# A change to a kernel

A Trainium2 kernel in Tile. Each change is traced through the code before it is run; then its result is given, and at the end why.

## The inputs

From the reference program:

~~~python
D_MODEL = 1024
BATCH = 1
SEQ = 2048
DEPTH = 1
GRID_W = 64
CTX_LEN = 256
HG_DIM = 128
HG_WIDTH = D_MODEL // 2
HG_HEADS = HG_WIDTH // HG_DIM
MLP_WIDTH = D_MODEL - HG_WIDTH
MLP_HEADS = 4
MLP_DIM = MLP_WIDTH // MLP_HEADS
MLP_CHUNK = 128
SCAN_CHUNK = 32
MIX_WIDTH = HG_WIDTH + MLP_WIDTH
PROJ_WIDTH = 5 * HG_WIDTH + 2 * MLP_WIDTH
D_FF = 2816
CONV_W = 3
EPS = 1e-6
kernel_name = "hybrid_hgrn2_gmlp_dit_prefix"
_drawn_inputs = setup_inputs
def setup_inputs(seed: int = 0) -> dict:
    key = jax.random.key(seed)
    ks = jax.random.split(key, 22)
    nrm = jax.random.normal
    L, D, F = DEPTH, D_MODEL, D_FF
    return {
        "x": nrm(ks[0], (BATCH, SEQ, D), jnp.float32),
        "c": nrm(ks[1], (BATCH, D), jnp.float32),
        "ctx": nrm(ks[2], (BATCH, CTX_LEN, D), jnp.float32),
        "c_ctx": nrm(ks[3], (D,), jnp.float32),
        "w_ada": nrm(ks[4], (L, D, 6 * D), jnp.float32) * (0.5 * D ** -0.5),
        "b_ada": nrm(ks[5], (L, 6 * D), jnp.float32) * 0.02,
        "norm_mix": 1.0 + 0.1 * nrm(ks[6], (L, D), jnp.float32),
        "norm_ffn": 1.0 + 0.1 * nrm(ks[7], (L, D), jnp.float32),
        "w_in": nrm(ks[8], (L, D, PROJ_WIDTH), jnp.float32) * D ** -0.5,
        "lb_logits_fwd": nrm(ks[9], (L, HG_WIDTH), jnp.float32),
        "lb_logits_bwd": nrm(ks[10], (L, HG_WIDTH), jnp.float32),
        "hg_norm": 1.0 + 0.1 * nrm(ks[11], (L, HG_WIDTH), jnp.float32),
        "sgu_norm_g": 1.0 + 0.1 * nrm(ks[12], (L, MLP_WIDTH), jnp.float32),
        "sgu_norm_b": 0.02 * nrm(ks[13], (L, MLP_WIDTH), jnp.float32),
        "w_spatial": nrm(ks[14], (L, MLP_HEADS, MLP_CHUNK, MLP_CHUNK), jnp.float32) * MLP_CHUNK ** -0.5,
        "b_spatial": 1.0 + 0.1 * nrm(ks[15], (L, MLP_HEADS, MLP_CHUNK), jnp.float32),
        "w_out": nrm(ks[16], (L, MIX_WIDTH, D), jnp.float32) * MIX_WIDTH ** -0.5,
        "w_up": nrm(ks[17], (L, D, 2 * F), jnp.float32) * D ** -0.5,
        "conv_w": nrm(ks[18], (L, CONV_W, CONV_W, F), jnp.float32) / CONV_W,
        "conv_b": 0.02 * nrm(ks[19], (L, F), jnp.float32),
        "w_down": nrm(ks[20], (L, F, D), jnp.float32) * F ** -0.5,
        "norm_final": 1.0 + 0.1 * nrm(ks[21], (D,), jnp.float32),
    }
def setup_inputs(seed=0):
    import zlib
    import numpy as np
    out = dict(_drawn_inputs(seed))
    spreads = {}
    factors = {'ctx': 200.0,
     'c_ctx': 123.725,
     'hg_norm': 3.737,
     'sgu_norm_g': 3.804,
     'sgu_norm_b': 25.181,
     'b_spatial': 3.641,
     'conv_b': 8.0}
    for name, (base, spread) in spreads.items():
        noise = np.random.default_rng([zlib.crc32(name.encode()), seed]).standard_normal(out[name].shape)
        drawn = base * np.exp(spread * noise) if base else spread * noise
        out[name] = __import__('jax').numpy.asarray(drawn.astype(out[name].dtype))
    for name, factor in factors.items():
        out[name] = (out[name] * factor).astype(out[name].dtype)
    return out
~~~

## The kernel

This version passes the check below. Parts that the changes do not touch are left out, as marked.

~~~python
from contextlib import ExitStack, nullcontext
import numpy as np
import concourse.bass as bass
from concourse import mybir
from concourse.masks import make_identity
from concourse._compat import with_exitstack
F32 = mybir.dt.float32
F32R = mybir.dt.float32r
BF16 = mybir.dt.bfloat16
U8 = mybir.dt.uint8
AF = mybir.ActivationFunctionType
ALU = mybir.AluOpType
# ... lines 13 to 18 stand in the diff
TH = SEQ // 2
NCH = TH // P
CTX = 256
HW = 512
NH = 4
FF = 2816
NF = FF // P
GW = 64
RH = TH // GW
EPS = 1e-6
LV = [1, 2, 4, 8, 16, 32, 64]
AL = 512
LATE = (5, 6, 7)
LAST = (4, 6, 5, 7)
def level_masks():
    i = np.arange(P)
    m = []
    for b in LV:
        same = (i[:, None] // (2 * b)) == (i[None, :] // (2 * b))
        opp = (i[:, None] // b) != (i[None, :] // b)
        m.append(same & opp)
    m.append(np.eye(P, dtype=bool))
    return np.ascontiguousarray(np.stack(m, 1).reshape(P, 8 * P).astype(np.float32))
def view(t, off, dims):
    return bass.AP(t.tensor, t.offset + off, [list(t.ap[0])] + [list(d) for d in dims])
class Tensor:
    def __init__(self, engine):
        self.engine, self.t = engine, 0.0
    def matmul(self, out, lhsT, rhs, **kw):
# ... lines 48 to 54 stand in the diff
        return self.engine.transpose(out, in_, identity)
class Kept:
    def __init__(self, engine, pin):
        self.engine, self.pin = engine, pin
    def __getattr__(self, name):
        f = getattr(self.engine, name)
        return lambda *a, **kw: self.pin(f(*a, **kw))
@with_exitstack
def tile_trunk(ctx, tc, x, c, cx, c_ctx, w_ada, b_ada, norm_mix, norm_ffn, w_in, hg_norm, sgu_g, sgu_b,
               w_sp, b_sp, w_out, w_up, conv_w, conv_b, w_down, norm_final, masks, out):
    nc = tc.nc
    V, S, G, T = nc.vector, nc.scalar, nc.gpsimd, Tensor(nc.tensor)
    ld = nc.sync.dma_start
    st = nc.sync.dma_start
    pin = tc.keep_in_program_order
    x = x[0]
    w_ada, w_in, w_out, w_up, w_down = w_ada[0], w_in[0], w_out[0], w_up[0], w_down[0]
    cst = ctx.enter_context(tc.tile_pool(name="cst", bufs=1))
    dr = ctx.enter_context(tc.tile_pool(name="dr", bufs=1, space=DRAM))
    ident = cst.tile([P, P], F32, name="ident")
    make_identity(nc, ident)
    ones_r = cst.tile([P, P], F32R, name="ones_r")
    nc.gpsimd.tensor_scalar(out=ones_r, in0=ident, scalar1=0.0, scalar2=1.0, op0=ALU.mult, op1=ALU.add)
    ones = ones_r.bitcast(F32)
    vec = cst.tile([P, 50], F32, name="vec")
    taps = cst.tile([P, 9 * NF], F32, name="taps")
    mhalf = cst.tile([P, 8], F32, name="mhalf")
    G.memset(mhalf, -0.5)
    nmix, nffn, hgn, sgg, sgb, cvb = (vec[:, 0:8], vec[:, 8:16], vec[:, 16:20], vec[:, 20:24], vec[:, 24:28], vec[:, 28:50])
    a1 = cst.tile([P, 2, 8], F32, name="a1")
    s1 = cst.tile([P, 2, 8], F32, name="s1")
    a2 = cst.tile([P, 8], F32, name="a2")
    s2 = cst.tile([P, 8], F32, name="s2")
    cs2 = cst.tile([P, 8, 2], F32, name="cs2")
    g_d = dr.tile([2, D], F32, name="g_d")
    oT_d = [dr.tile([P, NK, TH], F32, name=f"oT{hh}") for hh in range(2)]
    xh_d = dr.tile([P, NK, TH], F32, name="xh_d")
    xl_d = dr.tile([P, NK, TH], F32, name="xl_d")
    wo_d = dr.tile([P, NK, 2, D], F32, name="wo_d")
    wd_d = [dr.tile([P, 2, D], F32, name=f"wd{j}") for j in range(NF // 2)]
    xn_d = [dr.tile([P, D], F32, name=f"xn{i}") for i in range(2 * NCH)]
    def rstd(pool, ss, n, scale, bias=EPS, keep=lambda i: i, out=None):
# ... lines 97 to 101 left out
    def split(hi, lo, raw, eng=None, keep=lambda i: i):
        keep(S.copy(hi, raw))
        (eng or G).tensor_sub(lo, raw, hi.bitcast(F32))
    def mm3(ps, lhi, llo, rhi, rlo, first, last):
        T.matmul(ps, lhi, rhi, start=first, stop=False)
        T.matmul(ps, lhi, rlo, start=False, stop=False)
        T.matmul(ps, llo, rhi, start=False, stop=last)
    class Pump:
        def __init__(self):
            self.tasks, self.soon, self.at = [], [], 0.0
        def add(self, g):
            self.tasks.append(g)
        def later(self, fn, wait):
            self.soon.append((T.t + wait, fn))
        def step(self):
            while self.tasks:
                try:
                    wait = next(self.tasks[0])
                except StopIteration:
                    self.tasks.pop(0)
                    continue
                self.at = T.t + wait
                return
        def slot(self):
            due = [fn for at, fn in self.soon if at <= T.t]
            self.soon = [e for e in self.soon if e[0] > T.t]
            for fn in due:
                fn()
            if self.tasks and T.t >= self.at:
                self.step()
        def drain(self):
            while self.tasks:
                self.step()
        def flush(self):
            while self.soon:
                todo, self.soon = self.soon, []
                for _, fn in todo:
                    fn()
    hg_q, bg_q = Pump(), Pump()
    def slot():
        hg_q.slot()
        bg_q.slot()
    es1, esh, esk, esw = ExitStack(), ExitStack(), ExitStack(), ExitStack()
    with es1:
        ps = es1.enter_context(tc.tile_pool(name="ps1", bufs=1, space=PSUM, reuse_waits="tile"))
        p1 = es1.enter_context(tc.tile_pool(name="p1", bufs=1, reuse_waits="tile"))
        pm = es1.enter_context(tc.tile_pool(name="pm", bufs=1, reuse_waits="tile"))
        pk = esk.enter_context(tc.tile_pool(name="pk", bufs=1, side="right", reuse_waits="tile"))
        ph = esh.enter_context(tc.tile_pool(name="ph", bufs=1, side="right", reuse_waits="tile"))
# ... lines 151 to 157 stand in the diff
        def bank(tag):
            return ps.tile([P, 512], F32, tag=tag, name=tag, bufs={"pj": 3, "sc": 2, "mi": 3}[tag])
        def keep_busy(n):
            t = bank("pj")
            for i in range(n):
                T.matmul(t[:, :P], ident, ident, start=True, stop=True)
        def raw_tile():
            return p1.tile([P, D], F32, tag="raw", name="raw", bufs=3)
        w_raw, w_free = {}, [0, 1]
        def load_raw(key):
            raw = raw_tile().rearrange("p (k c) -> p k c", c=P)
            ld(raw, w_in[:, key[0]:key[0] + P].rearrange("(k p) c -> p k c", p=P))
            w_raw[key] = raw
        def split_w(key, eng=V):
            if key not in w_raw:
                load_raw(key)
            raw, at = w_raw.pop(key), w_free.pop(0)
            hi = p1.tile([P, NK, P], F32R, tag=f"whi{at}", name="whi", align_bytes=AL)
            lo = p1.tile([P, NK, P], F32R, tag=f"wlo{at}", name="wlo", align_bytes=AL)
            split(hi, lo, raw, eng)
            return hi, lo, at
        def x_sums():
            return pm.tile([P, 8], F32, tag="xss", name="xss", bufs=2)
        def x_square(xs, ss, i0=0, keep=pin):
            for i, xt in enumerate(xs):
                jk = pm.tile([P, D], BF16, tag="acc", name="xjk")
                keep(S.activation(jk, xt, AF.Square, accum_out=ss[:, i0 + i:i0 + i + 1]))
        def x_scale(xs, ss, keep=pin):
            r = rstd(pm, ss[:, :len(xs)], len(xs), 1.0 / D, keep=keep)
            for i, xt in enumerate(xs):
                keep(V.tensor_scalar(out=xt, in0=xt, scalar1=r[:, i:i + 1], scalar2=None, op0=ALU.mult))
        def x_mod(pt, which, k, hi, lo, n, eng):
            fl = pm.tile([P, 512], F32, tag="sig", name="xfl", bufs=2)
            V.tensor_scalar(out=fl[:, :n], in0=pt, scalar1=a1[:, which, k:k + 1], scalar2=s1[:, which, k:k + 1],
                            op0=ALU.mult, op1=ALU.add)
            S.activation(hi, pt, AF.Identity, bias=s1[:, which, k:k + 1], scale=a1[:, which, k:k + 1])
            eng.tensor_sub(lo, fl[:, :n], hi.bitcast(F32))
        def rows_of(src, t0, n):
            return [src[(t0 + i) * P:(t0 + i + 1) * P, :] for i in range(n)]
        cc = pm.tile([P, 2, 8], F32, name="cc")
        ld(cc[:, 0, :], c[0].rearrange("(p k) -> p k", k=8))
        ld(cc[:, 1, :], c_ctx.rearrange("(p k) -> p k", k=8))
        sg = pm.tile([P, 2, 8], F32, name="sg")
        wv = w_ada.rearrange("(p k) e -> p k e", k=8)
        wts, rows, pa, nxt = {}, {}, {}, {}
        pct = [bank("mi"), bank("mi"), bank("mi"), bank("sc")]
        xc = [raw_tile() for i in range(2)]
        acc = ph.tile([P, 2, 512], F32, tag="qs", name="acc")
# ... lines 206 to 211 left out
        bc = pm.tile([P, 16], F32, name="bc")
        def ada_products(g, k0, k1):
            if k0 == 0:
                pa[g] = bank("pj")
            for k in range(k0, k1):
                T.matmul(pa[g][:2, :], cs2[:, k, :], wts[g, k // 4][:, k % 4, :], start=(k == 0), stop=(k == 7))
        def ada_rows(g, tag):
            rows[g] = pm.tile([2, 512], F32, tag=tag, name="rows", bufs=2)
            S.copy(rows[g], pa.pop(g)[:2, :])
# ... lines 221 to 229 left out
        def ada_ones(w, to, o):
            for j in range(4):
                T.matmul(to[:, o + 2 * j:o + 2 * j + 2], acc[:, w, j * P:(j + 1) * P], ones[:, :2], start=True, stop=True)
            put_ada(1, to[:, o:o + 8].rearrange("p (j u) -> p u j", u=2)[:, :1, :], w, w + 1)
        def put_ada(g, cols, w0, w1):
            sl = slice(4 * (g % 2), 4 * (g % 2) + 4)
            dst = (s1, a1)[g // 2][:, w0:w1, sl]
            V.tensor_add(dst, cols, view(bc, 4 * g, [[0, w1 - w0], [1, 4]]))
            if g > 1:
                V.tensor_mul(dst, dst, view(vec, sl.start, [[0, w1 - w0], [1, 4]]))
        chl = pk.tile([P, NK, CTX], F32R, tag="F", name="ch", align_bytes=AL)
        cll = ph.tile([P, NK, CTX], F32R, tag="Q", name="cl", align_bytes=AL)
        def ctx_mod(k):
            pt = pct[k // 2][:, (k % 2) * 256:(k % 2) * 256 + 256]
            sc, sh = a1[:, 1, k:k + 1], s1[:, 1, k:k + 1]
            fl = pm.tile([P, 512], F32, tag="sig", name="xfl", bufs=2)
            if k < 4 or k == LAST[1]:
                S.activation(fl[:, :CTX], pt, AF.Identity, bias=sh, scale=sc)
                S.copy(chl[:, k, :], fl[:, :CTX])
            else:
                S.activation(chl[:, k, :], pt, AF.Identity, bias=sh, scale=sc)
                V.tensor_scalar(out=fl[:, :CTX], in0=pt, scalar1=sc, scalar2=sh, op0=ALU.mult, op1=ALU.add)
            V.tensor_sub(cll[:, k, :], fl[:, :CTX], chl[:, k, :].bitcast(F32))
        opened = {}
        def ctx_products(c, ks):
            hi, lo, _ = nxt[c, CTX]
            pj = opened[c, CTX]
            for k in ks:
                mm3(pj[:, :CTX], hi[:, k, :], lo[:, k, :], chl[:, k, :], cll[:, k, :], k == 0, False)
        xg = [ph.tile([P, D], F32, tag=t, name="xg", bufs=2) for t in ("vt", "vt", "sgt", "sgt")]
        x_rows = [x[i * P:(i + 1) * P, :] for i in range(2 * NCH)]
        with tc.manual_schedule():
# ... lines 262 to 264 left out
            vr = pm.tile([66, P], F32, tag="gu", name="vr", bufs=2)
# ... lines 266 to 279 left out
            small = bank("sc")
# ... lines 281 to 315 left out
            for c in (0, HW):
                opened[c, CTX] = bank("pj")
# ... lines 318 to 324 left out
        def x_first(g0, xs):
            for k in range(NK):
                pt = bank("mi")
                for i in range(4):
                    pin(T.transpose(pt[:, i * P:(i + 1) * P], xs[i][:, k * P:(k + 1) * P], ident))
                sl = slice(g0 * P, g0 * P + 512)
                x_mod(pt, 0, k, xh[:, k, sl], xl[:, k, sl], 512, V)
# ... lines 332 to 334 left out
        def x_start():
            xk = [pk.tile([P, 2, D], F32, tag="K", name="xk", bufs=2, align_bytes=AL) for i in range(2)]
# ... lines 337 to 340 left out
                for i in range(2 * q, 2 * q + 2):
                    pin(ld(xs[i], x_rows[4 + i]))
                if q:
                    x_scale(xg, ss)
                yield 2.0 + 3.0 * q
            for i, w in enumerate(x_first(0, xg)):
                if i in (1, 2):
                    x_square(xs[2 * i - 2:2 * i], ss2, 2 * i - 2)
                if i == 3:
                    x_scale(xs, ss2)
                yield w
            done.add("x0a")
            yield 3.0
            yield from x_first(4, xs)
        def x_second():
            xk = pk.tile([P, 2, D], F32, tag="K", name="xk2", bufs=2, align_bytes=AL)
            sp = pk.tile([P, 4, 512], F32R, tag="K", name="sp", bufs=2, align_bytes=AL)
            xs = [xk[:, 0, :], xk[:, 1, :]]
            n = 0
            for g in range(0, NCH, 2):
                for i in range(2):
                    ld(xs[i], x_rows[NCH + g + i])
                yield 6.0
                ss = x_sums()
                x_square(xs, ss)
                x_scale(xs, ss)
                yield 6.0
                for k in range(0, NK, 2):
                    pt = bank("mi")
                    for kk in range(2):
                        for i in range(2):
                            o = kk * 256 + i * P
                            pin(T.transpose(pt[:, o:o + P], xk[:, i, (k + kk) * P:(k + kk + 1) * P], ident))
                    b = 2 * (n % 2)
                    n += 1
                    for kk in range(2):
                        sl = slice(kk * 256, kk * 256 + 256)
                        x_mod(pt[:, sl], 0, k + kk, sp[:, b, sl], sp[:, b + 1, sl], 256, V if kk else G)
                    for t, d in ((0, xh_d), (1, xl_d)):
                        st(d[:, k:k + 2, g * P:g * P + 256], sp[:, b + t, :].bitcast(F32).rearrange("p (k c) -> p k c", k=2))
                    yield 2.2
        def misc():
# ... lines 383 to 389 stand in the diff
            bsb = pm.tile([P, NH, P], F32, tag="nt", name="bsb", bufs=2)
            ld(bsb, b_sp[0:1].broadcast_to([P, NH, P]))
            yield 5.0
            pv = bank("mi")
            for h in range(NH):
                T.transpose(pv[:, h * P:(h + 1) * P], wsr[:, h, :], ident)
            V.tensor_copy(wsT, pv.rearrange("p (h q) -> p h q", q=P))
            yield 2.5
            pv = bank("mi")
            for h in range(NH):
                T.matmul(pv[:, h * P:(h + 1) * P], ones, wsT[:, h, :], start=True, stop=True)
            for h in range(NH):
                V.scalar_tensor_tensor(out=rh[:, h, :], in0=pv[:, h * P:(h + 1) * P], scalar=sgb[:, h:h + 1],
                                       in1=bsb[:, h, :], op0=ALU.mult, op1=ALU.add)
            yield 0.0
        def conv_taps():
            cw = conv_w[0].rearrange("a b (f p) -> (a b f) p", p=P)
            for i in range(2):
                tr = pm.tile([99, P], F32, tag="nt", name="tr", bufs=2)
                ld(tr, cw[i * 99:(i + 1) * 99, :])
                yield 5.0
                pv = bank("mi")
                T.transpose(pv[:, :99], tr, ident[:99, :99])
                V.tensor_copy(taps[:, i * 99:(i + 1) * 99], pv[:, :99])
        def level_update(arr, W, B, tot, kk):
            n = W // (2 * B)
            nb = W // B
            o = view(arr, 0, [[2 * B, n], [W + B, 2], [1, B]])
            if kk:
                t = view(tot, nb + 1, [[2, n], [-(nb + 1), 2], [0, B]])
            else:
                t = view(tot, 1, [[2, n], [nb - 1, 2], [0, B]])
            if B < 4 and not kk:
                o = view(arr, 0, [[W + B, 2], [2 * B, n], [1, B]])
                t = view(tot, 1, [[nb - 1, 2], [2, n], [0, B]])
            V.tensor_mul(o, o, t)
        def next_tot(tot, W, B):
            nb = W // B
            od = B in (1, 4, 16, 64)
            t2 = ph.tile([P, 2 * (W // (2 if od else 4))], F32, tag=f"T{int(od)}", name="tot")
            t2 = t2[:, :nb].rearrange("p (d n) -> p d n", d=2)
            pin(V.tensor_mul(t2, tot[:, :, 0::2], tot[:, :, 1::2]))
            return t2
        def run_banks(banks, peek=None):
            keys = [(b[0], b[2]) for b in banks]
            tail = [(peek, 512)] if peek is not None else []
            for i, (col, n0, n, sink, pre) in enumerate(banks):
# ... lines 437 to 444 left out
                hi, lo, at = nxt[keys[i]]
# ... lines 446 to 448 left out
                pj = pj or bank("pj")
                sl = slice(n0, n0 + n)
                for k in ks:
                    if k and n == 512:
                        slot()
                    T.matmul(pj[:, :n], hi[:, k, :], hiT[:, k, sl], start=(k == 0), stop=False)
                    T.matmul(pj[:, :n], hi[:, k, :], loT[:, k, sl], start=False, stop=False)
                    T.matmul(pj[:, :n], lo[:, k, :], hiT[:, k, sl], start=False, stop=(k == NK - 1))
# ... lines 457 to 462 left out
        def sink_gate(F, K, d_t, d_k):
            def f(n0, n, pj):
                S.activation(F[:, d_t, n0:n0 + n], pj, AF.Sigmoid)
                S.activation(K[:, d_k, n0:n0 + n], pj, AF.Sigmoid, scale=-1.0)
            return f
        def sink_gate_x(F, K, d_t, d_k):
            def f(n0, n, pj):
                S.activation(F[:, d_t, n0:n0 + n], pj, AF.Sigmoid)
                if d_k == 0:
                    o = view(K, n0, [[TH + 1, 2], [2, n // 2]])
                else:
                    o = view(K, n0 + TH, [[1 - TH, 2], [2, n // 2]])
                S.activation(o, pj.rearrange("p (m h) -> p h m", h=2), AF.Sigmoid, scale=-1.0)
            return f
        def level_keys(K, B, tot, K2=None):
            W, nb = TH, TH // B
            K2 = K2 if K2 is not None else pk.tile([P, 2, W], F32, tag="K", name="K2", bufs=2, align_bytes=AL)
            if B == P // 2:
                n = W // (2 * B)
                src = [[2 * B, n], [B, 2], [1, B]]
                t = view(tot, nb + 1, [[2, n], [-(nb + 1), 2], [0, B]])
                V.tensor_mul(view(K2, 0, [[2 * B, n], [W + B, 2], [1, B]]), view(K, 0, src), t)
                S.copy(view(K2, W, [[2 * B, n], [B - W, 2], [1, B]]), view(K, W, src))
                return K2
            n = W // (4 * B)
            for row, (o, step, t0, ts) in enumerate(((0, 3 * B, nb + 1, 1 - nb), (B, B, 0, nb + 3))):
# ... lines 489 to 491 left out
                e.tensor_mul(view(K2, row * W + o, src), view(K, o, src), view(tot, t0, [[4, n], [ts, 2], [0, B]]))
                o2, step2 = (B, B) if row == 0 else (0, 3 * B)
                src = [[4 * B, n], [step2, 2], [1, B]]
                keep(S.copy(view(K2, row * W + o2, src), view(K, W + o2, src)))
            return K2
        def sink_v(vt):
            def f(n0, n, pj):
                vc = pm.tile([P, 512], F32, tag="vv", name="vv", bufs=2)
                S.copy(vc[:, :n], pj)
                def g():
                    pt = bank("mi")
                    for i in range(n // P):
                        T.transpose(pt[:, i * P:(i + 1) * P], vc[:, i * P:(i + 1) * P], ident)
                    S.copy(vt[:, n0:n0 + n], pt[:, :n])
                hg_q.later(g, 2.2)
            return f
        def ctx_state(h, F, K, vt):
            one = view(ones, 0, [[0, CTX]])
            for d, at, step in ((1, 2 * CTX - 1, -1), (0, 0, 1)):
                run = view(F, at, [[step, CTX]])
                V.tensor_tensor_scan(out=run, data0=run, data1=one, initial=1.0, op0=ALU.mult, op1=ALU.mult)
                o = view(K, (1 - d) * (CTX + 1), [[1, CTX - 1]])
                V.tensor_mul(o, o, view(F, d * (CTX + 1), [[1, CTX - 1]]))
            yield 5.0
            pt = bank("mi")
            for d in range(2):
                for i in range(2):
                    o = (2 * d + i) * P
                    T.transpose(pt[:, o:o + P], K[:, d, i * P:(i + 1) * P], ident)
            kt = ph.tile([P, 512], F32, tag="on", name="ckt", bufs=2)
            S.copy(kt, pt)
            yield 2.0
            pd = bank("mi")
# ... lines 525 to 529 left out
            S.copy(hf[h], pd[:, :P])
            S.copy(hb[h], pd[:, P:2 * P])
# ... lines 532 to 539 left out
        cS = ph.tile([P, 4, CTX], F32, tag="S", name="cS")
        cf = ph.tile([P, NCH + 1, P], F32, tag="fs", name="cf")
        cb = ph.tile([P, NCH + 1, P], F32, tag="bst", name="cb")
        sets = [(cS[:, 0:2, :], cS[:, 2:4, :], view(cb, 0, [[1, CTX]])),
                (view(cf, 0, [[CTX, 2], [1, CTX]]), view(cf, 2 * CTX, [[CTX, 2], [1, CTX]]), view(cb, CTX, [[1, CTX]]))]
# ... lines 545 to 548 left out
        for h in range(NH):
            F, K, vt = sets[h % 2]
            def pre(h=h):
                if h >= 2:
                    need(hg_q, ("ctx", h - 2))
                if h:
                    F, K, vt = sets[(h - 1) % 2]
                    hg_q.add(marked(ctx_state(h - 1, F, K, vt), ("ctx", h - 1)))
            banks += tile_banks(0 * HW + h * P, lambda F=F, K=K: sink_gate(F, K, 1, 0), CTX, pre)
            banks += tile_banks(1 * HW + h * P, lambda F=F, K=K: sink_gate(F, K, 0, 1), CTX)
# ... lines 559 to 566 left out
        def sgu(hh, h):
# ... lines 568 to 573 left out
            def su(n0, n, pj):
                u[n0] = pm.tile([P, 512], F32, tag="gu", name="gu", bufs=2)
                S.activation(u[n0], pj, AF.Gelu)
                both(n0)
            def sv(n0, n, pj):
                gv = pm.tile([P, 512], F32, tag="vv", name="gv", bufs=2)
                S.activation(gv, pj, AF.Gelu)
                def ln():
                    pt = bank("mi")
                    for i in range(4):
                        T.transpose(pt[:, i * P:(i + 1) * P], gv[:, i * P:(i + 1) * P], ident)
                    bs = pm.tile([P, 4, 6], F32, tag="bs", name="bs", bufs=2)
                    mv = pm.tile([P, 4, 2], F32, tag="mv", name="mv", bufs=2)
# ... lines 587 to 589 left out
                    r = rstd(pm, mv[:, :, 1], 4, 1.0)
                    nt = pm.tile([P, 512], F32, tag="nt", name="nt", bufs=2)
# ... lines 592 to 594 left out
                    def mix():
                        pz = bank("mi")
# ... lines 597 to 599 left out
                        V.scalar_tensor_tensor(out=nt.rearrange("p (c q) -> p c q", q=P),
                                               in0=pz.rearrange("p (c q) -> p c q", q=P), scalar=sgg[:, h:h + 1],
                                               in1=view(rh, h * P, [[0, 4], [1, P]]), op0=ALU.mult, op1=ALU.add)
# ... lines 603 to 608 left out
        def gate_later(hh, h, g0, on, r, sg):
            at = {"key": (hh, h), "to": (hh, h, g0, on, sg), "r": r}
            gates.append(at)
            hg_q.later(lambda: o_scale(at), 4.0)
            hg_q.later(lambda: gate_now(at), 7.5)
        def o_scale(at):
            r, on = at.pop("r", None), at["to"][3]
            if r is not None:
                V.tensor_mul(on.rearrange("p (c q) -> p c q", q=P), on.rearrange("p (c q) -> p c q", q=P),
                             view(r, 0, [[1, 4], [0, P]]))
        def gate_now(at):
            if at in gates:
                o_scale(at)
                gates.remove(at)
                o_gate(*at["to"])
        def gates_done():
            while gates:
                gate_now(gates[0])
        def o_tile():
            return ph.tile([P, 512], F32, tag="on", name="on", bufs=2)
        def o_norm(o):
            ss = ph.tile([P, 4], F32, tag="oss", name="oss", bufs=2)
            for i in range(4):
                jk = ph.tile([P, P], BF16, tag="ojk", name="ojk", bufs=2)
                S.activation(jk, o[:, i * P:(i + 1) * P], AF.Square, accum_out=ss[:, i:i + 1])
            return rstd(ph, ss, 4, 1.0 / P, out=ph.tile([P, 8], F32, tag="rk", name="rk", bufs=2))
        def o_gate(hh, h, g0, on, sg):
            pt = bank("mi")
            for i in range(4):
                T.transpose(pt[:, i * P:(i + 1) * P], on[:, i * P:(i + 1) * P], ident)
            ot = pm.tile([P, 512], F32, tag="ot", name="ot", bufs=2)
            V.scalar_tensor_tensor(out=ot, in0=pt, scalar=hgn[:, h:h + 1], in1=sg[:, g0:g0 + 512],
                                   op0=ALU.mult, op1=ALU.mult)
            st(oT_d[hh][:, h, g0:g0 + 512], ot)
        def chain(states, reverse, h0, tot):
            if not reverse:
                S.copy(states[:, 0, :], h0)
                for i in range(NCH):
                    o = h0 if i == NCH - 1 else states[:, i + 1, :]
                    V.scalar_tensor_tensor(out=o, in0=states[:, i, :], scalar=tot(i), in1=states[:, i + 1, :],
                                           op0=ALU.mult, op1=ALU.add)
            else:
                S.copy(states[:, NCH, :], h0)
                for i in range(NCH - 1, -1, -1):
# ... lines 653 to 680 stand in the diff
            K2 = pk.tile([P, 2, TH], F32, tag="K", name="K2", bufs=2, align_bytes=AL)
# ... lines 682 to 718 stand in the diff
                yield 4.2
            if (hh, h) == (1, NH - 1):
                wo_early("F")
            kt = pk.tile([P, 2, TH], F32, tag="K", name="kt", bufs=2, align_bytes=AL)
            for d in range(2):
                for g in range(0, TH, 512):
                    pt = bank("mi")
                    for i in range(4):
                        o = g + i * P
                        T.transpose(pt[:, i * P:(i + 1) * P], K[:, d, o:o + P], ident)
                    S.copy(kt[:, d, g:g + 512], pt)
            if (hh, h) == (1, NH - 1):
                wo_early("K")
            done.add((hh, h, "keys"))
            yield 2.5
            gates_done()
            fs = ph.tile([P, NCH + 1, P], F32, tag="fs", name="fs")
            bs_ = ph.tile([P, NCH + 1, P], F32, tag="bst", name="bs_")
            for d, dst, o in ((0, fs, 1), (1, bs_, 0)):
                for g in range(0, NCH, 4):
                    pd = bank("mi")
                    for i in range(4):
                        sl = slice((g + i) * P, (g + i + 1) * P)
                        T.matmul(pd[:, i * P:(i + 1) * P], kt[:, d, sl], vt[:, sl], start=True, stop=True)
                    S.copy(dst[:, o + g:o + g + 4, :], pd.rearrange("p (c t) -> p c t", t=P))
            if (hh, h) == (1, NH - 1):
                wo_early("K")
            yield 1.0
            chain(fs, False, hf[h], lambda i: tot[:, 1, i:i + 1])
            if hh == 1:
                chain(bs_, True, hb[h], lambda i: tot[:, 0, i:i + 1])
            else:
                S.copy(tb0[h], tot[:, 0, :])
                st(dh_d[h], bs_[:, :NCH, :].rearrange("p c t -> p (c t)"))
                st(qb_d[h], Q[:, 0, :])
                st(sg_d[h], sgt)
            yield 7.0 if hh == 1 else 4.0
            on = []
            for g in range(0, NCH, 4):
                po = bank("mi")
                for i in range(4):
                    ch = g + i
                    sl = slice(ch * P, (ch + 1) * P)
                    o = po[:, i * P:(i + 1) * P]
                    T.matmul(o, sc[:, ch, :], vt[:, sl], start=True, stop=False)
                    T.matmul(o, Q[:, 1, sl], fs[:, ch, :], start=False, stop=(hh == 0))
                    if hh == 1:
                        T.matmul(o, Q[:, 0, sl], bs_[:, ch + 1, :], start=False, stop=True)
                if hh == 1:
                    if g == 0:
                        gates_done()
                    on.append(o_tile())
                    S.copy(on[-1], po)
                    on[-1] = on[-1], o_norm(on[-1])
                else:
                    ot = pm.tile([P, 512], F32, tag="ot", name="op", bufs=2)
                    S.copy(ot, po)
                    st(op_d[h][:, g * P:g * P + 512], ot)
                yield 1.0
            for g in range(len(on)):
                gate_later(hh, h, g * 512, *on[g], sgt)
# ... lines 780 to 783 left out
        def wo_early(tag):
            wo_load(pk.tile([P, 2, D], F32R, tag=tag, name="wo", bufs=2 if tag == "K" else 1, align_bytes=AL))
        def deferred(h):
            Qb = ph.tile([P, 2, TH], F32, tag="Q", name="Qb", align_bytes=AL)[:, 0, :]
            sgt = ph.tile([P, NCH + 1, P], F32, tag="fs", name="sgb")[:, :NCH, :].rearrange("p c t -> p (c t)")
            op = ph.tile([P, TH], F32, tag="S", name="op")
            bs_ = ph.tile([P, NCH + 1, P], F32, tag="bst", name="bs2")
            ld(bs_[:, :NCH, :], dh_d[h].rearrange("p (c t) -> p c t", t=P))
# ... lines 792 to 797 left out
            on = []
            for g in range(0, NCH, 4):
                po = bank("mi")
# ... lines 801 to 803 left out
                sl = slice(g * P, g * P + 512)
                if g == 0:
                    gates_done()
                on.append(o_tile())
                V.tensor_add(on[-1], po, op[:, sl])
                on[-1] = on[-1], o_norm(on[-1])
                yield 1.0
            for g in range(2):
                gate_later(0, h, g * 512, *on[g], sgt)
        def ada_block(e):
            col = 2 * D + e * 512
            acc = pm.tile([P, 512], F32, tag="acc", name="acc")
# ... lines 816 to 825 left out
            pa = bank("mi")
            hf_ = e % 2
            if e in (0, 1, 6, 7):
                T.matmul(pa[:1, :], ones[:, :1], acc, start=True, stop=True)
                gr = pm.tile([P, 512], F32, tag="ot", name="gr", bufs=2)
                S.copy(gr[:1, :], pa[:1, :])
                st(g_d[e // 6:e // 6 + 1, hf_ * 512:hf_ * 512 + 512], gr[:1, :])
            else:
                for j in range(4):
                    T.matmul(pa[:, 2 * j:2 * j + 2], acc[:, j * P:(j + 1) * P], ones[:, :2], start=True, stop=True)
# ... lines 836 to 841 left out
        def w_out_ops():
            for n in range(2):
                cl = slice(n * 512, n * 512 + 512)
                g = pm.tile([P, 512], F32, tag="acc", name="g1")
                ld(g, g_d[0:1, cl].broadcast_to([P, 512]))
                for k in range(NK):
                    raw = raw_tile().rearrange("p (a c) -> p a c", a=2)
                    hi, w = raw[:, 0, :], raw[:, 1, :]
# ... lines 850 to 854 left out
                    else:
                        split(hi.bitcast(F32R), w.bitcast(F32R), w, V)
                        st(wo_d[:, k, :, cl], raw)
                    yield 1.5
        def w_down_ops():
            for n in range(2):
                cl = slice(n * 512, n * 512 + 512)
                g = pm.tile([P, 512], F32, tag="acc", name="g2")
                ld(g, g_d[1:2, cl].broadcast_to([P, 512]))
                for j in range(NF // 2):
# ... lines 865 to 867 left out
                    pin(V.tensor_mul(raw, raw, view(g, 0, [[0, 2], [1, 512]])))
                    st(wd_d[j][:, :, cl], raw)
                    yield 2.0
        def silu(dst, scale):
            def f(n0, n, pj):
                t = pm.tile([P, 512], F32, tag="sig", name="sig", bufs=2)
# ... lines 874 to 876 left out
        def head(hh, h):
# ... lines 878 to 880 left out
            def pre_v():
# ... lines 882 to 885 left out
                t["sgt"] = ph.tile([P, TH], F32, tag="sgt", name="sgt", bufs=2)
                t["vt"] = ph.tile([P, TH], F32, tag="vt", name="vt", bufs=2)
            def pre_q():
                if prev[0] >= 0:
                    need(hg_q, (prev[0], prev[1], "diag"))
                t["qs"] = ph.tile([P, TH], F32, tag="qs", name="qs")
            def pre_g():
# ... lines 893 to 902 left out
                t["K"] = pk.tile([P, 2, TH], F32, tag="K", name="K", bufs=2, align_bytes=AL)
            def post():
                hg_q.add(marked(hg(hh, h, t["F"], t["K"], t["qs"], t["vt"], t["sgt"]), (hh, h, "end")))
# ... lines 906 to 910 left out
            ff = tile_banks(0 * HW + h * P, lambda: sink_gate_x(t["F"], t["K"], 1, 0), TH, pre_g)
            fb = tile_banks(1 * HW + h * P, lambda: sink_gate_x(t["F"], t["K"], 0, 1))
# ... lines 913 to 942 left out
        for item in "f1 v2 b1 f2 u2 b2 f3 v3 u3 b3".split():
# ... lines 944 to 947 left out
            elif item[0] == "b":
# ... lines 949 to 969 left out
        def open_wo():
# ... lines 971 to 977 left out
            def load():
# ... lines 979 to 982 left out
                for n in range(2):
                    sl = slice(n * 512, n * 512 + 512)
                    for k in range(early, NK):
                        if k in LATE:
                            ld(wo[k][:, 1, sl].bitcast(F32), wo_d[:, k, 0, sl])
                        else:
                            ld(wo[k][:, :, sl].bitcast(F32), wo_d[:, k, :, sl])
# ... lines 990 to 1009 left out
        for n in range(2):
            sl = slice(n * 512, n * 512 + 512)
            for k in LATE:
                t = wo[k][:, :, sl]
                split(t[:, 0], t[:, 1], t[:, 1].bitcast(F32), V, pin)
    esx, esp = ExitStack(), ExitStack()
    pb = ctx.enter_context(tc.tile_pool(name="pb", bufs=1, reuse_waits="tile"))
    px = esx.enter_context(tc.tile_pool(name="px", bufs=1, reuse_waits="tile"))
    ps2 = esp.enter_context(tc.tile_pool(name="ps2", bufs=1, space=PSUM, reuse_waits="tile"))
    NR = 4
    xah = pb.tile([P, NR, 4, 512], F32R, tag="xah", name="xah", align_bytes=AL)
    xal = pb.tile([P, NR - 1, 4, 512], F32R, tag="xal", name="xal", align_bytes=AL)
# ... lines 1022 to 1042 left out
    class Unit:
# ... lines 1044 to 1055 left out
        def prep(self, i):
# ... lines 1057 to 1059 left out
            hi, lo = self.A[i]
# ... lines 1061 to 1063 left out
            split(hi, lo, (a11, a12, self.s2, a11, a21, a12, a22)[i])
            if i == 0:
                G.tensor_sub(a21, a11, a21)
            elif i == 1:
                pin(G.tensor_sub(self.s2, a22, a21))
            elif i == 2:
                G.tensor_add(a11, self.s2, a11)
            elif i == 3:
# ... lines 1072 to 1098 left out
    with tc.tile_pool(name="po", bufs=1, reuse_waits="tile") as po:
        def second_norm(hh, g0, xs, ss, bank_, first, step):
# ... lines 1101 to 1104 left out
            cl = slice(g0 // 2 * P, g0 // 2 * P + P)
            for k in range(4):
# ... lines 1107 to 1113 left out
                for kk, dims in ((0, [[7 * P, 2], [1, P]]), (1, [[4 * P, 2], [1, P]])):
                    kq = k + 4 * kk
                    pin(S.activation(view(fl, kk * P, dims),
                                     pt[:, kk * 256:kk * 256 + 256].rearrange("p (i c) -> p i c", c=P),
                                     AF.Identity, bias=s2[:, kq:kq + 1], scale=a2[:, kq:kq + 1]))
                pin(V.tensor_sub(fl[:, 3:5, :], view(fl, 7 * P, [[-2 * P, 2], [1, P]]), view(fl, 0, [[7 * P, 2], [1, P]])))
                V.tensor_sub(fl[:, 2, :], fl[:, 5, :], fl[:, 3, :])
                V.tensor_sub(fl[:, 6, :], fl[:, 1, :], fl[:, 2, :])
                hi = px.tile([P, 7, P], F32R, tag="yst", name="yst", bufs=2)
                a = b = 0
                if hh == 0:
                    a, b = NR, NR - 1
                    S.copy(xah[:, :, k, cl], fl[:, :a, :])
                    V.tensor_sub(xal[:, :, k, cl], fl[:, :b, :], xah[:, :b, k, cl].bitcast(F32))
                    V.tensor_sub(yf[:, b:a, :], fl[:, b:a, :], xah[:, b:a, k, cl].bitcast(F32))
                split(hi[:, a:, :], yf[:, a:7, :], fl[:, a:7, :], V)
                st(yd[hh][:, 0, a:, k, cl], hi[:, a:, :].bitcast(F32))
                st(yd[hh][:, 1, b:, k, cl], fl[:, b:7, :])
                yield step
        tiles = [(0, g) for g in range(NCH)] + [(1, g) for g in range(NCH)]
# ... lines 1134 to 1197 left out
    B = [[xah[:, i] if i < NR else None, xal[:, i] if i < NR - 1 else None] for i in range(7)]
# ... lines 1199 to 1201 left out
        B[i][w] = yf[:, n]
# ... lines 1203 to 1208 left out
    for i in range(4):
        V.memset(view(gp[i], 0, [[(RH + 1) * RW, 2], [1, RW]]), 0.0)
        V.memset(view(gp[i], 0, [[RW, RH + 2], [RW - 1, 2]]), 0.0)
    def g_rows(hh, f, n2):
        return view(gp[f % 4], (1 + 2 * n2) * RW + 1, [[4 * RW, 4], [RW, 2], [1, GW]])
    def v_cols(hh, f, n2):
        return view(vals[hh, f], hh * GW + n2 * P, [[2 * P, 4], [1, P]])
# ... lines 1216 to 1224 left out
    def conv(hh, f, e):
# ... lines 1226 to 1228 left out
        if hh:
            S.copy(cp[:, :GW], e[:, 0, :])
# ... lines 1231 to 1248 left out
        if hh == 0:
            pin(S.activation(vt[:, :TH - GW], cp[:, :TH - GW], AF.Gelu))
            S.copy(e[:, 0, :], cp[:, TH - GW:])
# ... lines 1252 to 1289 left out
    def after(u, i, p):
# ... lines 1291 to 1294 left out
        if i in (0, 2, 3):
            S.copy(u.u2 if i == 2 else u.u, p)
            return
        c, n2, add = {1: (0, 0, u.u), 4: (1, 1, u.u), 5: (0, 1, None), 6: (1, 0, u.u2)}[i]
        if kind == "g":
# ... lines 1300 to 1302 left out
            if i == 5:
                S.copy(o, quad(p, kind))
# ... lines 1305 to 1336 left out
    def down(pd, n, i, first, last):
        mh, ml, wh, wl = ops[n]
        sl = slice(i * P, (i + 1) * P)
        mm3(pd, mh[:, sl], ml[:, sl], wh, wl, first, last)
# ... lines 1341 to 1354 left out
    for n, (u, i) in enumerate(prods):
# ... lines 1356 to 1363 left out
        elif i == 4:
            u.z = zbank()
        p = zbank() if i == 1 else u.z if i in (4, 6) else u.x
        hi, lo = u.A[i]
        order = [(k, 0, t) for k in range(4) for t in range(2)] + [(k, 1, 0) for k in range(4)]
        for m, (k, w, t) in enumerate(order):
            T.matmul(p, (hi, lo)[w][:, k, :], B[i][t][:, k, :], start=(m == 0 and i in (0, 1, 4)),
# ... lines 1371 to 1390 left out
        if n in (NP - 4, NP - 3, NP - 2):
            j = n - NP + 4
            if j == 0:
                mhl = pb.tile([P, 3, 2, TH], F32R, tag="xal", name="mhl", align_bytes=AL)
# ... lines 1395 to 1402 left out
    V = Kept(nc.vector, pin)
    def banks():
        return [ps3.tile([P, 512], F32, tag="dn", name="dn", bufs=8) for i in range(NCH)]
    pds = banks()
    for n in range(3):
        for i in range(NCH):
# ... lines 1409 to 1411 left out
    sT = pb.tile([P, NR * 4 * 512], F32, tag="xah", name="sT", align_bytes=AL)
# ... lines 1413 to 1415 left out
    odd += [pd_.tile([P, 2, 512], F32, name=f"odd{i}") for i in range(5, NCH)]
    even = [pd_.tile([P, 2, 512], F32, name=f"even{i}") for i in range(NCH)]
# ... lines 1418 to 1431 left out
    def load(n):
# ... lines 1433 to 1436 left out
        elif q == 1:
            ra[n] = get(mr(), a_src(0, 1, j)), get(wr(), b_src(1, 0, j))
            rb[n] = get(mr(), a_src(1, 0, j)), get(wr(), b_src(0, 1, j))
        elif q == 2:
            ra[n] = sS[:, j, :], sTj(j)
            rb[n] = get(mr(), a_src(0, 0, j)), get(wr(), b_src(1, 1, j))
        elif q == 3:
            ra[n] = sS[:, j, :], sTj(j)
            rb[n] = get(mr(), a_src(0, 1, j)), None
        elif q == 4:
            ra[n] = get(mr(), a_src(0, 0, j)), get(wr(), b_src(1, 1, j))
            rb[n] = get(mr(), a_src(1, 0, j)), get(wr(), b_src(0, 1, j))
        elif q == 5:
            ra[n] = sS[:, j, :], get(wr(), b_src(1, 1, j))
            rb[n] = None, get(wr(), b_src(1, 0, j))
        elif q == 6:
# ... lines 1453 to 1464 left out
    def prepare(n):
# ... lines 1466 to 1477 left out
        elif q == 2:
            V.tensor_sub(S_, S_, a2_)
            V.tensor_sub(T_, b2, T_)
        elif q == 3:
            V.tensor_sub(S_, a2_, S_)
        elif q == 5:
# ... lines 1484 to 1498 left out
        V.scalar_tensor_tensor(out=t, in0=t, scalar=r[:, 0:1], in1=nf, op0=ALU.mult, op1=ALU.mult)
        st(out[ti * P:(ti + 1) * P, :], t)
    xts, odd_ss = {}, {}
    def odd_rows(i):
# ... lines 1503 to 1506 left out
        V.tensor_scalar(out=odd_ss[i][:, 1:2], in0=odd_ss[i][:, 1:2], scalar1=D * EPS, scalar2=None, op0=ALU.add)
        if i == NCH - 1:
# ... lines 1509 to 1515 left out
    def odd_out(i):
        o, r = odd[i], roots[i]
        if i < NCH - 1:
            row_out(NCH + i, flat(o), r)
            return
        V.scalar_tensor_tensor(out=o[:, 0, :], in0=o[:, 0, :], scalar=r[:, 0:1], in1=nf[:, :512],
                               op0=ALU.mult, op1=ALU.mult)
        S.mul(o[:, 1, :], o[:, 1, :], r[:, 0:1])
        for n in (1, 0):
            st(out[(NCH + i) * P:(NCH + i + 1) * P, n * 512:n * 512 + 512], o[:, n, :])
    side = []
    def sums_behind(q, i):
# ... lines 1528 to 1530 left out
        elif q == 3:
# ... lines 1532 to 1535 left out
        elif q == 4:
            def f():
                V.tensor_add(o[:, 1, :], o[:, 1, :], o[:, 0, :])
                xts[i] = get(mr(), xn_d[NCH + i])
# ... lines 1540 to 1542 left out
            if i == NCH - 1:
                side.extend([lambda: odd_rows(i - 1), lambda: odd_rows(i)])
        elif q == 5:
# ... lines 1546 to 1550 left out
    def evict(q, i, pd):
        o, e = odd[i], even[i]
        if q in (0, 2):
            pin(S.copy(o[:, q // 2, :], pd))
        elif q in (1, 5):
            V.tensor_add(e[:, q // 5, :], pd, e[:, q // 5, :])
        elif q in (3, 4):
# ... lines 1558 to 1567 left out
    for n in range(3, 7 * NJ - NB):
# ... lines 1569 to 1571 left out
        if n in range(4, 4 + NCH):
# ... lines 1573 to 1587 left out
        for i in range(NCH):
# ... lines 1589 to 1595 left out
    for i in range(NCH):
# ... lines 1597 to 1601 left out
    odd_out(NCH - 1)
_INS = ["x", "c", "ctx", "c_ctx", "w_ada", "b_ada", "norm_mix", "norm_ffn", "w_in", "hg_norm", "sgu_norm_g", "sgu_norm_b",
        "w_spatial", "b_spatial", "w_out", "w_up", "conv_w", "conv_b", "w_down", "norm_final"]
def kernel(**inputs):
# ... lines 1606 to 1611 left out
    args = [nc.dram_tensor(n, a.shape, mybir.dt.from_np(a.dtype), kind="ExternalInput").ap() for n, a in arrays.items()]
# ... lines 1613 to 1617 left out
~~~

## The check

Each version is built for the chip and then run in the instruction-level simulator with its race detector on. The run must end, and the outputs must be finite and agree with the reference within bounds. A version can fail by a data race, a semaphore race, a deadlock, NaN or inf, wrong values, a read of memory that it has not written, or a refusal by the build. The simulator fills memory that was never written with NaN and refuses most reads of bytes that still belong to an earlier tile. Tile gives a tile its slot at its first write; tiles of one tag take their slots in the order in which the code first writes them, while other ready work may be reordered; a deadlock over slots is found when the kernel is built. The race detector takes semaphore waits and drains, with what follows from them, as order. Queue order serves between TensorE's matmuls and transposes, except in the row-tile case below; on another engine it does not order a compute instruction's write after an earlier compute instruction's read, whatever the distance. It also counts as data races, when nothing orders them, two engines on one PSUM bank and 32-partition quadrant, reads included; two matmuls from different row tiles of one tiling mode into one bank and quadrant; and two Pool instructions in which different Q7 cores both read or both write the same 16 partitions, the cores being counted from each operand's start partition. A wait on an engine's compute instruction covers its earlier compute instructions. Most reads of SBUF or PSUM bytes last written under another tensor's name are refused, padding included.

## Change 1, to the kernel above

~~~diff
--- before.py
+++ after.py
@@ -13,6 +13,8 @@
 PSUM = bass.MemoryType.PSUM
 DRAM = bass.MemoryType.DRAM
 P = 128
+HB = 64
+QB = 32
 D = 1024
 NK = D // P
 SEQ = 2048
@@ -48,7 +50,8 @@
         n = 1
         for _, count in rhs.ap[1:]:
             n *= count
-        self.t += n / 2400 + 0.0135 if rhs.dtype == F32R else 2 * max(0.112, n / 1200 + 0.005)
+        m = lhsT.ap[-1][1] / P
+        self.t += n / 2400 + 0.0135 if rhs.dtype == F32R else 2 * m * max(0.112 * m, n / 1200 + 0.005)
         return self.engine.matmul(out, lhsT, rhs, **kw)
     def transpose(self, out, in_, identity):
         self.t += 0.109
@@ -151,7 +154,7 @@
         wa = [p1.tile([P, NK, TH], F32, tag=t, name="wa", align_bytes=AL) for t in ("xl", "xh")]
         wsT = pm.tile([P, NH, P], F32, name="wsT")
         rh = pm.tile([P, NH, P], F32, name="rh")
-        msk = pm.tile([P, 8, P], U8, name="msk")
+        msk = pm.tile([P, 8, QB], U8, name="msk")
         hf = [pm.tile([P, P], F32, name=f"hf{h}") for h in range(NH)]
         hb = [pm.tile([P, P], F32, name=f"hb{h}") for h in range(NH)]
         tb0 = [pm.tile([P, NCH], F32, name=f"tb0_{h}") for h in range(NH)]
@@ -383,7 +386,8 @@
             for l in range(0, 8, 4):
                 mf = pm.tile([P, 4, P], F32, tag="gu", name="mf", bufs=2)
                 ld(mf, masks.rearrange("p (l j) -> p l j", j=P)[:, l:l + 4, :])
-                V.tensor_copy(msk[:, l:l + 4, :], mf)
+                for e in range(0, P, QB):
+                    V.tensor_copy(msk[e:e + QB, l:l + 4, :], mf[e:e + QB, :, e:e + QB])
             yield 1.0
             wsr = pm.tile([P, NH, P], F32, tag="nt", name="wsr", bufs=2)
             ld(wsr, w_sp[0].rearrange("h p q -> p h q"))
@@ -653,28 +657,23 @@
                     o = h0 if i == 0 else states[:, i, :]
                     V.scalar_tensor_tensor(out=o, in0=states[:, i + 1, :], scalar=tot(i), in1=states[:, i, :],
                                            op0=ALU.mult, op1=ALU.add)
-        def column_sums(to, hi, lo):
-            T.matmul(to, ones_r, hi, start=True, stop=False)
-            T.matmul(to, ones_r, lo, start=False, stop=True)
+        def column_sums(to, prod):
+            for e in range(0, P, QB):
+                T.matmul(view(to[e:e + QB], 0, [[QB, NCH], [1, QB]]), ones[:, :QB],
+                         view(prod, e, [[P, NCH], [1, QB]]), start=True, stop=True)
         def hg(hh, h, F, K, qs, vt, sgt):
             Q = ph.tile([P, 2, TH], F32, tag="Q", name="Q", align_bytes=AL)
-            kd = Q[:, 0, :]
+            kd = ph.tile([P, TH], F32, tag="S", name="kd")
             V.tensor_add(kd, K[:, 0, :], K[:, 1, :])
             V.tensor_mul(kd, kd, qs)
-            kh = ph.tile([P, TH], F32R, tag="S", name="kh")
-            kl = ph.tile([P, TH], F32R, tag="T1", name="kl")
-            S.copy(kh, kd)
             V.tensor_mul(Q[:, 1, :], qs, F[:, 1, :])
-            V.tensor_sub(kl, kd, kh.bitcast(F32))
             V.tensor_mul(Q[:, 0, :], qs, F[:, 0, :])
             yield 6.5
-            pbs = [bank("sc") for g in range(2)]
-            for g in range(2):
-                sl = slice(g * 512, g * 512 + 512)
-                column_sums(pbs[g], kh[:, sl], kl[:, sl])
-            sc = ph.tile([P, NCH, P], F32, tag="S", name="sc")
-            for g in range(2):
-                S.copy(sc[:, 4 * g:4 * g + 4, :], pbs[g].rearrange("p (c t) -> p c t", t=P))
+            pb = bank("sc")
+            column_sums(pb, kd)
+            near = ph.tile([P, NCH + 1, P], F32, tag="fs", name="fs")[:, :2, :]
+            near = near.rearrange("p c (u t) -> p (c u) t", t=QB)
+            S.copy(near, pb[:, :NCH * QB].rearrange("p (c t) -> p c t", t=QB))
             done.add((hh, h, "diag"))
             yield 1.6
             gates_done()
@@ -682,37 +681,35 @@
             kn = K2[:, 0, :]
             V.tensor_mul(view(kn, 0, [[1, 2], [2, TH // 2]]), view(K, 1, [[-1, 2], [2, TH // 2]]),
                          view(Q, 0, [[TH + 1, 2], [2, TH // 2]]))
-            knl = ph.tile([P, TH], F32R, tag="T1", name="knl")
-            knh = [ph.tile([P, 512], F32R, tag="on", name="knh", bufs=2) for g in range(2)]
-            for g in range(2):
-                sl = slice(g * 512, g * 512 + 512)
-                S.copy(knh[g], kn[:, sl])
-                V.tensor_sub(knl[:, sl], kn[:, sl], knh[g].bitcast(F32))
             yield 3.2
             tot = F
             for l, B in enumerate(LV):
-                dims = [[2 * B, P // (2 * B)], [TH + B, 2], [1, B]]
-                if B < 4:
-                    dims = [[TH + B, 2], [2 * B, P // (2 * B)], [1, B]]
-                if B == P // 2:
-                    dims = dims[1:]
-                for g in range(0, NCH, 4):
-                    pb = bank("sc")
-                    if B == 1:
-                        column_sums(pb, knh[g // 4], knl[:, g * P:g * P + 512])
-                    for i in range(4) if B > 1 else ():
-                        off = (g + i) * P
-                        o = pb[:, i * P:(i + 1) * P]
+                pb = bank("sc")
+                M = max(QB, B)
+                pq = pb[:, :NCH * M].rearrange("p (c t) -> p c t", t=M)
+                if B == 1:
+                    column_sums(pb, kn)
+                for i in range(NCH) if B > 1 else ():
+                    for e in range(0, P, M):
+                        o, q = pq[e:e + M, i, :], i * P + e
+                        d = [[2 * B, M // (2 * B)], [TH + B, 2], [1, B]]
                         if B < 4:
-                            o = view(pb, i * P, [[B, 2], [2 * B, P // (2 * B)], [1, B]])
-                        T.matmul(o, K[:, 0, off:off + P], view(Q, off, dims), start=True, stop=True)
-                    if B == P // 2:
-                        pq = pb.rearrange("p (c t) -> p c t", t=P)
-                        S.copy(sc[:B, g:g + 4, B:], pq[:B, :, B:])
-                        S.copy(sc[B:, g:g + 4, :B], pq[B:, :, :B])
-                        continue
-                    V.copy_predicated(sc[:, g:g + 4, :], view(msk, l * P, [[0, 4], [1, P]]),
-                                      pb.rearrange("p (c t) -> p c t", t=P))
+                            o = view(o, 0, [[B, 2], [2 * B, M // (2 * B)], [1, B]])
+                            d = [d[1], d[0], d[2]]
+                        if B >= QB:
+                            d, q = [[1, B]], i * P + (e if e & B else TH + e + B) - (e & B)
+                        T.matmul(o, K[:, 0, i * P + e:i * P + e + M], view(Q, q, d), start=True, stop=True)
+                if B < QB:
+                    V.copy_predicated(near, view(msk, l * QB, [[0, NCH], [1, QB]]), pq)
+                if B == QB:
+                    sc = ph.tile([P, NCH, P], F32, tag="S", name="sc")
+                    for e in range(0, P, QB):
+                        q = slice(e, e + QB)
+                        S.copy(sc[q, :, q], near[q])
+                if B >= QB:
+                    for e in range(0, P, B):
+                        q = slice(e, e + B)
+                        S.copy(sc[q, :, e ^ B:(e ^ B) + B], pq[q])
                 level_update(Q, TH, B, tot, False)
                 K, K2 = level_keys(K, B, tot, K2), None
                 tot = next_tot(tot, TH, B)
~~~

### Trace

1. Hunks.
- `HB`, `QB = 32`: constants; `HB` is unused in the printed lines.
- `Tensor.matmul`: the time estimate shrinks with the column count `m`, so the `Pump` emits work at other points.
- `msk`: [P, 8, 128] becomes [P, 8, 32], U8.
- `misc`: four `V.tensor_copy`, one per quadrant.
- `column_sums`: four column-tile matmuls into one "sc" bank; `kd` moves to tag "S"; `kh`, `kl` go; `near` is a new tile of tag "fs".
- Level loop: `knl`, `knh` go; one "sc" bank per level; `sc` (tag "S") is allocated at B = 32.

2. `msk`. For e = 0, 32, 64, 96, `msk[e:e+32, l:l+4, :]` takes `mf[e:e+32, :, e:e+32]`. Input and output start on the same partition, with one SBUF input. For B ≤ 16 the mask depends only on positions inside a 32-block, so the diagonal block is the right one. `l` = 0 and 4 fill all 8 rows. The read `view(msk, l * QB, [[0, NCH], [1, QB]])` runs for l = 0..4 and ends at byte 159 of 256.

3. `column_sums` shapes. NCH = 8. The output view is `[[32, 8], [1, 32]]`, columns 0..255 of partitions e..e+31, 1 KiB, inside one bank. The moving view is `prod` at `e + 128*c + t`; the largest is 96 + 896 + 31 = 1023 < TH. N = 256. `ones[:, :QB]` is a 128×32 fp32 stationary; the output starts at 0/32/64/96, which is the column tile position the Trainium skill page "TensorE: Matmul & The Clock Gate" requires. Result: partition e+m, column (c, t) holds the column sum of token 128c+e+t for every m. For `kd`, the diagonal entry (e+t, c, t) is the needed one; the others are filler to be overwritten.

4. Do the four matmuls conflict in one bank? All use 128 rows from partition 0, so one row tile, and different quadrants. Each has `start=True, stop=True` and nothing accumulates. The Trainium skill page "PSUM — Partial Sum Buffer" states that `first_mm` clears bits, not data, over bank × written quadrants, so earlier outputs stay readable. No conflict arises.

5. `near`. `[:, :2, :]` of a [P, 9, 128] tile, rearranged with t = 32: c = 2, u = 4, shape [P, 8, 32]. `S.copy(near, pb[:, :256]...)` reads columns 0..255 on all 128 partitions, all written in step 3, and writes the whole of `near` before any predicated copy. Its name is "fs", the same as the later state tile, but each is first written under its own tile: the later `fs` gets rows 1..8 from `S.copy(dst[...])` and row 0 from `chain`.

6. Slot of "fs" (one buffer). Order in `hg`: `near` written, last read at B = 32 by `S.copy(sc[q, :, q], near[q])`, then `fs`. Earlier holders: the previous head's `fs`, last read by the `po` matmuls in that `hg`, which the queue `hg_q` runs to the end before the next task; and `cf`, read by `ctx_state`, earlier in the same queue.

7. The suspicion: `deferred` takes `sgt` from tag "fs" ("sgb"), and its readers `o_gate` are emitted late through `gate_later` (`hg_q.later(..., 7.5)`), or by `gates_done()`. If an `hg` follows a `deferred` in the queue, is `near` written while gates on "sgb" are pending? In `hg` the first `gates_done()` stands after `S.copy(near, ...)` and `yield 1.6`. The old code allocated "fs" only after the second `gates_done()`. Timing by hand: `deferred` ends at time t, gates are due at t + 7.5; `step` pops it and runs `hg` to `yield 6.5`, so the second segment comes at t + 6.5 or the first slot after. In `slot()` due callbacks run before `step`, but t + 6.5 < t + 7.5, and slots come every three F32R matmuls, 3 × (512/2400 + 0.0135) = 0.68, so a slot falls in that window. Then `S.copy(near)` is traced before `o_gate` of "sgb".

8. Does that order form a cycle? `S.copy(near)` needs the "fs" slot, freed after `V.scalar_tensor_tensor(out=ot, in0=pt, ..., in1=sg[...])`. That needs `pt` ("mi" bank, transposes of `on`), `o_scale` (due at t + 4, already emitted) and an "ot" slot, freed by stores. None of these needs `near`, provided Tile reorders the ready work ahead, which it may do across tags. A "mi" or "ot" tile traced between the two would matter; `gates_done()` follows in the very next `hg` segment, and tiles from the projections in between depend on ScalarE work of other tags. Where `deferred` is queued is left out, so the adjacency is not established, and no cycle is shown by the printed lines.

9. Tag "S". `kd` [P, 1024] is read only by `column_sums`, and `sc` is first written five levels later. The previous holder `sc`, `op` or `cS` was read before the old `kh` took the slot at the same point. Q row 0 is now written once, by `V.tensor_mul(Q[:, 0, :], ...)`, before `kn` reads it.

10. Levels B = 1..16, M = 32. B = 1: `column_sums(pb, kn)`, with `kn` fully written (offsets 0/1, step 2). K2 is overwritten by `level_keys` afterwards under Tile's tracking. B = 2: d becomes `[[1026, 2], [4, 8], [1, 2]]`, output `[[2, 2], [4, 8], [1, 2]]`, 32 columns each, largest output offset 2 + 28 + 1 = 31. B = 16: `[[32, 1], [1040, 2], [1, 16]]`; i = 7, e = 96: q = 992, last element 992 + 1040 + 15 = 2047, inside Q. Low half-blocks read row 0, high half-blocks row 1, as the old `dims`. The stationary `K[:, 0, 128i+e : +32]` gives keys on partitions e..e+31. All 32 outputs fill columns 0..255 before `copy_predicated`, which has one PSUM input, and mask and `near` both start at partition 0.

11. B = 32. e = 0: q = 128i + 1024 + 32, row 1, queries 32..63; copy goes to columns 0^32 = 32..63. e = 32: q = 128i + 0, row 0, columns 0..31. e = 64: row 1, 96..127. e = 96: q = 128i + 64, row 0, columns 64..95. All match `e ^ B`.

12. B = 64, M = 64, `pq` spans 512 columns, one bank. e = 0: row 1, queries 64..127; e = 64: row 0, queries 0..63. Output partitions 0..63 and 64..127. Coverage of `sc` per quadrant: own block from `near`, neighbour block at B = 32, other half at B = 64: all 128 columns. Only ScalarE reads these banks; at B < 32 only VectorE does.

13. Removed waits: the splits only fed the removed matmuls; "T1" and "on" lose users, which frees slots. Plain fp32 matmuls on `kd`, `kn` keep precision. Space shrinks by 768 bytes in `msk`.

14. Weighing. Indices, coverage and PSUM use close in steps 3, 4 and 10 to 12. The remaining possibilities are a slot deadlock on "fs" after `deferred` (steps 7 and 8, not shown) and a refusal of the fp32 32-column tiles. The riskiest new access is `S.copy(near, ...)` into the "fs" slot; it is closed by the following `gates_done()`, which emits the readers of "sgb" without dependence on `near`. The forecast is a pass.

Verdict before the run: it passes the check (chance of passing: 66 in 100).

### Result

The version passed the check. It also gave the right result on a Trainium2 chip.

## Why change 1 passed

A near version read memory that it had not written, or went out of bounds:

~~~text
RuntimeError: Attempt to read data for psum tensor sc_2151 (id: 100) accessed memory that's potentially conflicting with
  - sc_148 (line 162, id: 4)
~~~

From that version to this one (the hunks that bear on the fault; 2 others are left out):

~~~diff
--- before.py
+++ after.py
@@ -660,5 +660,5 @@
         def column_sums(to, prod):
             for e in range(0, P, QB):
-                T.matmul(view(to[e:e + QB], e % HB, [[HB, NCH], [1, QB]]), ones[:, :QB],
+                T.matmul(view(to[e:e + QB], 0, [[QB, NCH], [1, QB]]), ones[:, :QB],
                          view(prod, e, [[P, NCH], [1, QB]]), start=True, stop=True)
         def hg(hh, h, F, K, qs, vt, sgt):
@@ -672,7 +672,7 @@
             pb = bank("sc")
             column_sums(pb, kd)
-            cs_ = ph.tile([P, NCH + 1, P], F32, tag="fs", name="fs")[:, :NCH // 2, :].rearrange(
-                "p c (u t) -> p (c u) t", t=HB)
-            S.copy(cs_, pb.rearrange("p (c t) -> p c t", t=HB))
+            near = ph.tile([P, NCH + 1, P], F32, tag="fs", name="fs")[:, :2, :]
+            near = near.rearrange("p c (u t) -> p (c u) t", t=QB)
+            S.copy(near, pb[:, :NCH * QB].rearrange("p (c t) -> p c t", t=QB))
             done.add((hh, h, "diag"))
             yield 1.6
@@ -686,28 +686,29 @@
             for l, B in enumerate(LV):
                 pb = bank("sc")
-                pq = pb.rearrange("p (c t) -> p c t", t=HB)
-                M = QB if B == 2 else HB
+                M = max(QB, B)
+                pq = pb[:, :NCH * M].rearrange("p (c t) -> p c t", t=M)
                 if B == 1:
                     column_sums(pb, kn)
                 for i in range(NCH) if B > 1 else ():
                     for e in range(0, P, M):
-                        d = [[TH + B, 2], [2 * B, M // (2 * B)], [1, B]]
-                        o = pq[e:e + M, i, e % HB:e % HB + M]
-                        q = i * P + e
+                        o, q = pq[e:e + M, i, :], i * P + e
+                        d = [[2 * B, M // (2 * B)], [TH + B, 2], [1, B]]
                         if B < 4:
                             o = view(o, 0, [[B, 2], [2 * B, M // (2 * B)], [1, B]])
-                        elif B < HB:
                             d = [d[1], d[0], d[2]]
-                        else:
-                            d, q = [[1, B]], i * P + (TH + B) * (e == 0)
+                        if B >= QB:
+                            d, q = [[1, B]], i * P + (e if e & B else TH + e + B) - (e & B)
                         T.matmul(o, K[:, 0, i * P + e:i * P + e + M], view(Q, q, d), start=True, stop=True)
-                if B == HB:
+                if B < QB:
+                    V.copy_predicated(near, view(msk, l * QB, [[0, NCH], [1, QB]]), pq)
+                if B == QB:
                     sc = ph.tile([P, NCH, P], F32, tag="S", name="sc")
-                    for e in (0, HB):
-                        q = slice(e, e + HB)
-                        S.copy(sc[q, :, q], cs_[q])
-                        S.copy(sc[q, :, HB - e:P - e], pq[q])
-                else:
-                    V.copy_predicated(cs_, view(msk, l * HB, [[0, NCH], [1, HB]]), pq)
+                    for e in range(0, P, QB):
+                        q = slice(e, e + QB)
+                        S.copy(sc[q, :, q], near[q])
+                if B >= QB:
+                    for e in range(0, P, B):
+                        q = slice(e, e + B)
+                        S.copy(sc[q, :, e ^ B:(e ^ B) + B], pq[q])
                 level_update(Q, TH, B, tot, False)
                 K, K2 = level_keys(K, B, tot, K2), None
~~~

The easiest place to break is the read of an "sc" PSUM bank, because each matmul now writes only one 32-partition quadrant (two at B = 64). The check refuses most reads of bytes that still belong to an earlier tile, copies out of a PSUM bank included, so here every evacuation must stay inside what this tile's matmuls wrote.

In the near version `column_sums` wrote `view(to[e:e + QB], e % HB, [[HB, NCH], [1, QB]])`. Quadrants e = 0 and 64 got columns 0..31 of each 64-block, and e = 32 and 96 got columns 32..63. That is 256 of 512 columns per partition. `S.copy(cs_, pb.rearrange("p (c t) -> p c t", t=HB))` then read all 512. The message fits: a read of `sc_2151` met bytes of the earlier `sc_148`. It does not name the reader, which is likely this copy, as the first such read. The `V.copy_predicated(cs_, ..., pq)` at B = 1 and B = 2 had the same half coverage.

This version packs the outputs with `[[QB, NCH], [1, QB]]` into columns 0..255 and reads `pb[:, :NCH * QB]`. In the level loop `pq = pb[:, :NCH * M]` with `M = max(QB, B)` spans 256 columns up to B = 32 and 512 at B = 64. The outputs `pq[e:e + M, i, :]` fill that span on every partition. The earlier kernel's full 128-partition matmuls filled the whole bank.

The trace in hindsight. Steps 5, 10 and 12 decided it: each PSUM read was matched with the columns its matmuls wrote, 256 for M = 32 and 512 for M = 64. Step 9 slips in saying that only `column_sums` reads `kd`: `V.tensor_mul(kd, kd, qs)` reads it too, earlier, so the argument about the "S" slot stands. Step 14 named the "fs" slot as the riskiest place, while the near version's failure points at PSUM coverage. Steps 7 and 8 rested on left-out lines, namely where `deferred` is queued. The result settles both open doubts: the build found no slot deadlock on "fs", and it accepted the fp32 matmuls with 32-column stationaries.

To carry over. When matmuls are narrowed to write only some partitions or columns of a PSUM bank, list the columns written per quadrant and check that every copy or predicated copy out of that bank reads no wider, masked elements included.
